# A change to a kernel

A Trainium2 kernel in Tile for eight cores. Each change is traced through the code before it is run; then its result is given, and at the end why.

## The inputs

From the reference program:

~~~python
D_MODEL = 1024
BATCH = 1
SEQ = 256
DEPTH = 1
CHUNK = 64
ROPE_THETA = 10000.0
NORM_EPS = 1e-6
MLA_HEADS = 8
MLA_Q_LORA = 384
MLA_KV_LORA = 256
MLA_NOPE = 128
MLA_ROPE = 64
MLA_V = 128
MLA_QK = MLA_NOPE + MLA_ROPE
MLA_Q_BLOCK = 128
DSA_HEADS = 8
DSA_HEAD_DIM = 128
IDX_HEADS = 8
IDX_HEAD_DIM = 64
IDX_ROPE = 32
DSA_TOPK_MAX = 256
DSA_Q_BLOCK = 16
N_BRANCHES = 2
IN_SPLIT_SIZES = (
    MLA_Q_LORA,
    MLA_KV_LORA,
    MLA_ROPE,
    3 * DSA_HEADS * DSA_HEAD_DIM,
    IDX_HEADS * IDX_HEAD_DIM,
    IDX_HEAD_DIM,
    IDX_HEADS,
    N_BRANCHES * D_MODEL,
)
D_IN = (MLA_Q_LORA + MLA_KV_LORA + MLA_ROPE + 3 * DSA_HEADS * DSA_HEAD_DIM
        + IDX_HEADS * IDX_HEAD_DIM + IDX_HEAD_DIM + IDX_HEADS + N_BRANCHES * D_MODEL)
N_EXPERTS = 32
MOE_TOP_K = 4
D_EXPERT = 1024
SWIGLU_LIMIT = 7.0
SWIGLU_ALPHA = 1.702
MOE_BLOCK = 128
kernel_name = "hybrid_mla_dsa_gated_moe_block"
_drawn_inputs = setup_float32
def setup_float32(seed: int = 0) -> dict:
    key = jax.random.key(0)
    ks = jax.random.split(key, 20)
    def w(k, shape, fan_in):
        return jax.random.normal(k, shape, jnp.float32) * (fan_in ** -0.5)
    def gain(k, shape):
        return 1.0 + 0.05 * jax.random.normal(k, shape, jnp.float32)
    def bias(k, shape, scale=0.01):
        return scale * jax.random.normal(k, shape, jnp.float32)
    L = DEPTH
    return {
        "x": jax.random.normal(ks[0], (BATCH, SEQ, D_MODEL), jnp.float32),
        "norm_attn_g": gain(ks[1], (L, D_MODEL)),
        "w_in": w(ks[2], (L, D_MODEL, D_IN), D_MODEL),
        "q_lora_g": gain(ks[3], (L, MLA_Q_LORA)),
        "kv_lora_g": gain(ks[4], (L, MLA_KV_LORA)),
        "w_uq": w(ks[5], (L, MLA_Q_LORA, MLA_HEADS * MLA_QK), MLA_Q_LORA),
        "w_uk": w(ks[6], (L, MLA_KV_LORA, MLA_HEADS * MLA_NOPE), MLA_KV_LORA),
        "w_uv": w(ks[7], (L, MLA_KV_LORA, MLA_HEADS * MLA_V), MLA_KV_LORA),
        "w_o_mla": w(ks[8], (L, MLA_HEADS * MLA_V, D_MODEL), MLA_HEADS * MLA_V),
        "w_o_dsa": w(ks[9], (L, DSA_HEADS * DSA_HEAD_DIM, D_MODEL), DSA_HEADS * DSA_HEAD_DIM),
        "b_gate": bias(ks[10], (L, N_BRANCHES * D_MODEL), 0.1),
        "w_out": w(ks[11], (L, D_MODEL, D_MODEL), D_MODEL),
        "norm_ffn_g": gain(ks[12], (L, D_MODEL)),
        "w_router": w(ks[13], (L, D_MODEL, N_EXPERTS), D_MODEL),
        "b_router": bias(ks[14], (L, N_EXPERTS)),
        "w_gate_up": w(ks[15], (L, N_EXPERTS, D_MODEL, 2 * D_EXPERT), D_MODEL),
        "b_gate_up": bias(ks[16], (L, N_EXPERTS, 2 * D_EXPERT)),
        "w_down": w(ks[17], (L, N_EXPERTS, D_EXPERT, D_MODEL), D_EXPERT),
        "b_down": bias(ks[18], (L, N_EXPERTS, D_MODEL)),
        "norm_final_g": gain(ks[19], (D_MODEL,)),
    }
def setup_float32(seed=0):
    import zlib
    import numpy as np
    out = dict(_drawn_inputs(seed))
    spreads = {}
    factors = {'q_lora_g': 2.893, 'b_gate_up': 8.0, 'b_down': 8.0}
    for name, (base, spread) in spreads.items():
        noise = np.random.default_rng([zlib.crc32(name.encode()), seed]).standard_normal(out[name].shape)
        drawn = base * np.exp(spread * noise) if base else spread * noise
        out[name] = __import__('jax').numpy.asarray(drawn.astype(out[name].dtype))
    for name, factor in factors.items():
        out[name] = (out[name] * factor).astype(out[name].dtype)
    return out
def setup_inputs():
    return {k: jnp.asarray(v).astype(jnp.bfloat16) for k, v in setup_float32(0).items()}
~~~

## The kernel

This version passes the check below. Parts that the changes do not touch are left out, as marked.

~~~python
import numpy as np
import ml_dtypes
import concourse.bass as bass
import concourse.tile as tile
from concourse import mybir
BF = mybir.dt.bfloat16
F32 = mybir.dt.float32
F16 = mybir.dt.float16
AF = mybir.ActivationFunctionType
OP = mybir.AluOpType
AX = mybir.AxisListType
G8 = [list(range(8))]
C8 = ("core_a", "core_b", "hbm")
EPS = 1e-6
NEG_MASK = -1e30
REPL = -3e38
OFF = -1e9
CAP = 64
NPS = 6
MAGIC = float(0x5F3759DF - (1 << 22))
NSLOT = 28
def input_shard_spec():
# ... lines 23 to 35 left out
def _tables():
    def cs(rot, rows):
        half = rot // 2
        inv = (10000.0 ** (-np.arange(half, dtype=np.float32) / half)).astype(np.float32)
        ang = np.arange(256, dtype=np.float32)[None, :] * inv[:, None]
        c = np.ones((rows, 256), np.float32)
        s = np.zeros((rows, 256), np.float32)
        c[:half] = np.cos(ang)
        c[half:rot] = np.cos(ang)
        s[:half] = np.sin(ang)
        s[half:rot] = np.sin(ang)
        return c, s
    def perm(rot, rows):
        half = rot // 2
        m = np.zeros((rows, rows), np.float32)
        for i in range(half):
            m[i + half, i] = -1.0
            m[i, i + half] = 1.0
        return m
    ident = np.eye(128, dtype=np.float32)
# ... lines 56 to 65 left out
    iota = np.tile(np.concatenate([np.arange(64), np.arange(64)])[None].astype(np.float32), (128, 1))
# ... lines 67 to 71 left out
    z = np.zeros((64, 256), np.float32)
    mid = np.concatenate([ident, pI, np.concatenate([cI, cI]), np.concatenate([sI, sI])], 1)
    rot = np.concatenate([ident, pD, pM, cD, sD, np.concatenate([cM, z]), np.concatenate([sM, z])], 1)
    late = np.concatenate([tri, iota, sel, sel4], 1)
    bf = ml_dtypes.bfloat16
    return ident.astype(bf), mid, rot.astype(np.float16), late.astype(bf)
def kernel(tc, ins, outs):
    nc = tc.nc
    pe, act, dve, pool_e, sp = nc.tensor, nc.scalar, nc.vector, nc.gpsimd, nc.sync
    SYNC = mybir.DependencyInfo(mybir.DependencyClass.Sync, mybir.DependencyReason.DATA)
    out = outs[0]
    x_d = ins["x"][0]
    w_in = ins["w_in"][0]
    id_np, cf_np, cr_np, cl_np = _tables()
    id_d = nc.inline_tensor(id_np, name="const_ident")
    cf_d = nc.inline_tensor(cf_np, name="const_mid")
    cr_d = nc.inline_tensor(cr_np, name="const_rot")
    cl_d = nc.inline_tensor(cl_np, name="const_late")
    pid = nc.partition_id()
    import contextlib
    with contextlib.ExitStack() as st:
        cp = st.enter_context(tc.sbuf_pool(name="keep", bufs=1))
        def T(shape, dt, name):
            return cp.tile(shape, dt, name=name)
        ex1 = T([128, 8, 256], BF, "ex1")
        ex2 = T([128, 8, 256], F16, "ex2")
        ex3 = T([128, 8, 256], F16, "ex3")
        ob_all = T([128, 8, 256], F16, "ob_all")
        PW = 196
        xg_all = T([128, 8, 2, PW], BF, "xg_all")
        qi_all = ex1
        mg_all = ex1[:].bitcast(F16)
        l_all = ex2[0:98, :, :]
        a2a = ex2[:].bitcast(BF).rearrange("p a b -> p (a b)")
        oa_all = ex3
        fin_all = ex3[:].bitcast(BF)
        bufs = [ex1, ex2, ex3, ob_all, xg_all]
        cc = st.enter_context(tc.collective(replica_groups=G8, shared_outs=[b[:] for b in bufs], sems=8))
        sem_i = [0]
        def bcast(dst, src, **kw):
            s = cc.sems[sem_i[0]]
            sem_i[0] += 1
            inc = cc.remote_dma_broadcast_einops(dst, src, remote_sem=s, **kw)
            cc.wait_inc(s, inc, acquire=[dst])
        def newton(eng, tl, y, half, tmp):
            I32 = mybir.dt.int32
            if eng is pool_e:
                eng.tensor_scalar(y.bitcast(I32), half.bitcast(I32), -0.5, MAGIC, op0=OP.mult, op1=OP.add)
                for _ in range(2):
                    eng.tensor_tensor(tmp, y, y, op=OP.mult)
                    eng.tensor_tensor(tmp, tmp, half, op=OP.mult)
                    eng.tensor_scalar(tmp, tmp, -1.0, 1.5, op0=OP.mult, op1=OP.add)
                    eng.tensor_tensor(y, y, tmp, op=OP.mult)
                return
            eng.tensor_scalar(y.bitcast(I32), half.bitcast(I32), -0.5, MAGIC, op0=OP.mult, op1=OP.add)
            for _ in range(2):
                eng.tensor_tensor(tmp, y, y, op=OP.mult)
                eng.tensor_tensor(tmp, tmp, half, op=OP.mult)
                eng.scalar_tensor_tensor(y, tmp, -1.5, y, op0=OP.add, op1=OP.mult)
        wpool = st.enter_context(tc.sbuf_pool(name="wstream", bufs=NSLOT))
        b1_cm = tc.sbuf_pool(name="b1", bufs=1)
        b1 = b1_cm.__enter__()
        a_cm = tc.sbuf_pool(name="pa_", bufs=1)
        ap0 = a_cm.__enter__()
        def B(shape, dt, name):
            return b1.tile(shape, dt, name=name)
        def A(shape, dt, name):
            return ap0.tile(shape, dt, name=name)
        def wcols(c0, n):
            return w_in[:, c0:c0 + n].rearrange("(k p) n -> p k n", p=128)
        def wdyn(base, n):
            return w_in[:, bass.ds(pid * n + base, n)].rearrange("(k p) n -> p k n", p=128)
        stream = []
        WP = []
        def throttle(d):
            if len(stream) >= 3:
                tc.add_manual_dep(d.ins, stream[-3].ins.name, SYNC, reason="throttle")
            stream.append(d)
        xt = [A([128, 1024], BF, f"x{t}") for t in range(2)]
        ident_t = T([128, 128], BF, "ident")
        ident = ident_t[:]
        ga8 = B([8, 128], BF, "ga8")
        wI = A([128, 8, 136], BF, "wI")
# ... lines 155 to 161 left out
        sp.dma_start(out=xt[0][:], in_=x_d[0:128, :])
        act.dma_start(out=xt[1][:], in_=x_d[128:256, :])
        sp.dma_start(out=ident, in_=id_d[:, :])
        act.dma_start(out=ga8[:], in_=ins["norm_attn_g"][0].rearrange("(k p) -> k p", p=128))
        sp.dma_start(out=wI[:, :, 0:64], in_=wdyn(3776, 64))
        act.dma_start(out=wI[:, :, 64:136], in_=wcols(4288, 72))
        sp.dma_start(out=cf[:], in_=cf_d[:, :])
        identf, permI, cosI, sinI = cf[:, 0:128], cf[:, 128:256], cf[:, 256:512], cf[:, 512:768]
        pool_e.memset(wL[:, :, 48:64], 0.0)
        sp.dma_start(out=wL[:, :, 0:48], in_=wdyn(0, 48))
        sp.dma_start(out=wL[:, :, 64:96], in_=wdyn(384, 32))
        pool_e.memset(lg[:], 0.0)
        sp.dma_start(out=lg[0:48, :], in_=ins["q_lora_g"][0][bass.ds(pid * 48, 48)].rearrange("(p o) -> p o", o=1))
        sp.dma_start(out=lg[64:96, :], in_=ins["kv_lora_g"][0][bass.ds(pid * 32, 32)].rearrange("(p o) -> p o", o=1))
        throttle(sp.dma_start(out=wV[:], in_=wdyn(704 + 2048, 128)))
        for j in range(2):
            throttle(sp.dma_start(out=wQK[:, :, j, :], in_=wdyn(704 + 1024 * j, 128)))
        NCL = 128 + 128 + 64 + 256 * 4
        cl = B([128, NCL], F16, "cl")
        throttle(sp.dma_start(out=cl[:], in_=cr_d[:, :]))
        o = [0]
        def cut(n):
            o[0] += n
            return cl[:, o[0] - n:o[0]]
        identh, permD, permM = cut(128), cut(128), cut(64)
        cosD, sinD, cosM, sinM = cut(256), cut(256), cut(256), cut(256)
        cl2 = T([128, 352], BF, "cl2")
        tri, iota, selc, selc4 = cl2[:, 0:128], cl2[:, 128:256], cl2[:, 256:320], cl2[:, 320:352]
        throttle(sp.dma_start(out=wR[:], in_=wcols(640, 64)))
        for j in range(2):
            throttle(sp.dma_start(out=wG[:, :, j, :], in_=wdyn(4360 + 1024 * j, 128)))
        stg = B([128, 128], BF, "stg")
        pool_e.memset(stg[:], 0.0)
        sp.dma_start(out=stg[72:74, :], in_=ins["b_gate"][0].rearrange("(j n) -> j n", j=2)[:, bass.ds(pid * 128, 128)])
        sp.dma_start(out=stg[0:8, :], in_=ins["norm_ffn_g"][0].rearrange("(k p) -> k p", p=128))
        sp.dma_start(out=stg[8:72, :], in_=ins["b_gate_up"][0].rearrange("e (j p) -> (e j) p", p=128))
        sp.dma_start(out=stg[74:75, :], in_=ins["norm_ffn_g"][0][bass.ds(pid * 128, 128)].rearrange("(o p) -> o p", o=1))
        wuq = B([48, 8, 192], BF, "wuq")
        throttle(sp.dma_start(out=wuq[:], in_=ins["w_uq"][0].rearrange("(r p) n -> p r n", p=48)))
        wukv = B([96, 8, 2, 128], BF, "wukv")
        sp.dma_start(out=wukv[64:96, :, 0, :], in_=ins["w_uk"][0].rearrange("(r p) n -> p r n", p=32))
        sp.dma_start(out=wukv[64:96, :, 1, :], in_=ins["w_uv"][0].rearrange("(r p) n -> p r n", p=32))
        woa = B([128, 8, 128], BF, "woa")
        wob = B([128, 8, 128], BF, "wob")
        wou = B([128, 8, 128], BF, "wou")
        xc = B([128, 2, 128], BF, "xc")
        sp.dma_start(out=xc[:], in_=x_d[:, bass.ds(pid * 128, 128)].rearrange("(t p) n -> p t n", p=128))
        wr = B([128, 32], BF, "wr")
        sp.dma_start(out=wr[:], in_=ins["w_router"][0])
        brb = B([128, 32], BF, "brb")
        sp.dma_start(out=brb, in_=ins["b_router"][0:1, :].to_broadcast([128, 32]))
        bdn = T([128, 1024], BF, "bdn")
        pool_e.memset(bdn[:], 0.0)
        gfin = T([128, 256], BF, "gfin")
        def load_piece(i):
            e, j = divmod(i, 12)
            w = wpool.tile([128, 2048], BF, tag="w", name=f"w{i}")
            if j < 8:
                c0 = (j % 2) * 1024 + (j // 2) * 256
                src = ins["w_gate_up"][0, e][:, c0:c0 + 256].rearrange("(k p) n -> p k n", p=128)
                dst = w[:].rearrange("p (k n) -> p k n", k=8)
            else:
                r0 = (j - 8) * 256
                src = ins["w_down"][0, e][r0:r0 + 256, :].rearrange("(k p) n -> p k n", p=128)
                dst = w[:].rearrange("p (k n) -> p k n", k=2)
            throttle(sp.dma_start(out=dst, in_=src))
            WP.append(dst)
        for i in range(NSLOT):
            load_piece(i)
            if i == 3:
                throttle(sp.dma_start(out=woa[:], in_=ins["w_o_mla"][0].rearrange("(r p) n -> p r n", p=128)))
                throttle(sp.dma_start(out=wob[:], in_=ins["w_o_dsa"][0].rearrange("(r p) n -> p r n", p=128)))
                throttle(sp.dma_start(out=wou[:], in_=ins["w_out"][0].rearrange("(r p) n -> p r n", p=128)))
                sp.dma_start(out=bdn[0:4, :], in_=ins["b_down"][0])
                sp.dma_start(out=cl2[:], in_=cl_d[:, :])
            if i == 6:
                for q in range(4):
                    sp.dma_start(out=gfin[q * 32:(q + 1) * 32, :], in_=ins["norm_final_g"][q * 256:(q + 1) * 256].rearrange("(o n) -> o n", o=1).to_broadcast([32, 256]))
        maskc = B([128, 256], BF, "maskc")
        pool_e.memset(maskc[:], 0.0)
        pool_e.memset(maskc[0:64, 192:256], NEG_MASK)
        blk = B([96, 98], BF, "blk")
        pool_e.memset(blk[:], 0.0)
        pool_e.memset(blk[0:48, 96:97], 1.0)
        pool_e.memset(blk[64:96, 97:98], 1.0)
        ones = T([128, 128], BF, "ones")
        pool_e.memset(ones[:], 1.0)
        selres = T([128, 2, 32], BF, "selres")
        pool_e.memset(selres[:], 0.0)
        sumsel = B([98, 2], F16, "sumsel")
        lgf = B([96, 1], F32, "lgf")
        gat = B([128, 8], F32, "gat")
        gfn = T([128, 8], F32, "gfn")
        gownf = B([128, 1], F32, "gownf")
        bgf = B([128, 2], F32, "bgf")
        wrf = B([128, 32], F32, "wrf")
        bguf = T([128, 4, 16], F32, "bguf")
        blk4 = T([128, 128], F32, "blk4")
        onesrow = T([128, 4, CAP], BF, "onesrow")
        with tc.psum_pool(name="ps", bufs=NPS) as pp, tc.psum_pool(name="pst", bufs=2) as pt:
            E = mybir.EngineType
            ms_cm = tc.manual_schedule(engines={E.PE, E.Activation, E.DVE, E.Pool})
            ms_cm.__enter__()
            ap = b1
            wk = tc.sbuf_pool(name="wk", bufs=2)
            wk_cm, wk = wk, wk.__enter__()
            def PS(name, dt=F32, n=512):
                return pp.tile([128, n], dt, tag="mm", name=name)
            def PT(name):
                return pt.tile([128, 1024], BF, tag="tp", name=name)
            hT = ap0.tile([128, 8, 256], BF, name="hT")
            hL = ap0.tile([128, 8, 256], BF, name="hL")
            xf = [xt[t][:].bitcast(F32) for t in range(2)]
            tI, m1f, m2f = xf[0][:, 0:256], xf[0][:, 256:512], xf[1][:, 0:256]
            rb = ap.tile([128, 256], F32, name="rb")[:]
            hLf = hL[:].rearrange("p a b -> p (a b)").bitcast(F32)
            ss = ap.tile([128, 2], F32, name="ss")
            rs = ap.tile([128, 2], F32, name="rs")
            hms = ap.tile([128, 2], F32, name="hms")
            ntm = ap.tile([128, 2], F32, name="ntm")
            identk = ap.tile([128, 128], F32, name="identk")
            tps = [(PT if i < 2 else (lambda n: PS(n, BF, 1024)))(f"tp{i}") for i in range(4)]
            def xT(k):
                return tps[k // 2][:, k % 2 * 256:(k % 2 + 1) * 256]
            act.activation(hL[:, 4:8, :].rearrange("p a b -> p (a b)"), xt[0][:], AF.Square, accum_out=ss[:, 0:1])
            tg = PS("tg", BF, 1024)
            pe.transpose(tg[:, 0:8], ga8[:], ident[0:8, 0:8])
# ... lines 289 to 313 left out
            def headw(t):
                for k in range(8):
                    pe.matmul(psW[:, t * 8:t * 8 + 8], hT[:, k, t * 128:(t + 1) * 128], wI[:, k, 128:136], start=(k == 0), stop=False)
                    pe.matmul(psW[:, t * 8:t * 8 + 8], hL[:, k, t * 128:(t + 1) * 128], wI[:, k, 128:136], start=False, stop=(k == 7))
# ... lines 318 to 324 left out
            qi = ap.tile([128, 256], BF, name="qi")
# ... lines 326 to 329 left out
            widx = ap.tile([128, 2, 8], F32, name="widx")
            dve.tensor_copy(widx[:], psW[:, 0:16].rearrange("p (t r) -> p t r", t=2))
            hN = hT[:].bitcast(F16)
            def norm_h(ks):
                for k in ks:
                    dve.scalar_tensor_tensor(hN[:, k, :], xT(k), gat[:, k:k + 1], rb, op0=OP.mult, op1=OP.mult)
            kih = ap.tile([128, 256], BF, name="kih")
            kil = ap.tile([128, 256], BF, name="kil")
# ... lines 338 to 342 left out
            norm_h(order[2:8])
            def proj(ps, w, m, part=slice(0, 8)):
                for i, k in list(enumerate(order))[part]:
                    pe.matmul(ps[0:m, 0:256], w(k), hN[:, k, :], start=(i == 0), stop=(i == 7))
            def across(src, idf, name):
                ps = PS(name)
                for t in range(2):
                    pe.matmul(ps[:, t * 128:(t + 1) * 128], src[:, t:t + 1].to_broadcast([128, 128]), idf, start=True, stop=True)
                return ps
# ... lines 352 to 354 left out
            work = [ap.tile([128, 128], F32, name="work0"), ap.tile([128, 256], F32, name="work1")]
            rls = [cf[:, 256:768], xf[0], hLf[:, 0:512], hLf[:, 512:1024]]
            def raw(t, r0, n, rl):
                nk = 128 * (t + 1)
                ps = PS("psi")
                for i in range(n):
                    dst = ps[:, i * nk:(i + 1) * nk]
                    pe.matmul(dst, qi_all[:, r0 + i, t * 128:(t + 1) * 128], kih[:, 0:nk], start=True, stop=False)
                    pe.matmul(dst, qi_all[:, r0 + i, t * 128:(t + 1) * 128], kil[:, 0:nk], start=False, stop=True)
                act.activation(rl, ps[:], AF.Relu)
                return [rl[:, i * nk:(i + 1) * nk] for i in range(n)]
            def accum(g, r1, r0):
                for i in range(4):
                    r = 4 * g + i
                    for t, rl in ((1, r1), (0, r0)):
                        nk = 128 * (t + 1)
                        prev = maskc[:, 256 - nk:256] if r == 0 else work[t][:]
                        dve.scalar_tensor_tensor(work[t][:], rl[i], widx[:, t, r:r + 1], prev, op0=OP.mult, op1=OP.add)
            pool_e.tensor_copy(lgf[:], lg[:])
            psL = PS("psL")
            lsb = ap.tile([98, 256], F16, name="lsb")
            sqL = ap.tile([96, 256], BF, name="sqL")
# ... lines 377 to 390 left out
            v_d = ap.tile([128, 2, 128], F16, name="v_d")
            qT = ap.tile([128, 256], F16, name="qT")
            kT = ap.tile([128, 256], F16, name="kT")
            krT = ap.tile([64, 256], F16, name="krT")
            def rope(ps, sc, n, perm, cos, sin, dst):
                tt = wk.tile([128, 256], F16, tag="tt", name="tt")
                m1 = wk.tile([128, 256], F16, tag="m1", name="m1")
                m2 = wk.tile([128, 256], F16, tag="m2", name="m2")
                act.activation(tt[0:n, :], ps[0:n, 0:256], AF.Copy, scale=sc)
                pool_e.tensor_tensor(m1[0:n, :], tt[0:n, :], cos, op=OP.mult)
                def fin():
                    rp = PS("rp")
                    pe.matmul(rp[0:n, 0:256], perm, tt[0:n, :], start=True, stop=True)
                    act.copy(m2[0:n, :], rp[0:n, 0:256])
                    pool_e.tensor_tensor(m2[0:n, :], m2[0:n, :], sin, op=OP.mult)
                    pool_e.tensor_tensor(dst, m1[0:n, :], m2[0:n, :], op=OP.add)
# ... lines 407 to 426 left out
            gts = [ap.tile([128, 256], F32, name=f"gt{j}") for j in range(2)]
# ... lines 428 to 432 left out
            a_cm.__exit__(None, None, None)
            wk_cm = tc.sbuf_pool(name="wk2", bufs=2, reuse_waits="tile")
            wk = wk_cm.__enter__()
            b2_cm = tc.sbuf_pool(name="b2", bufs=1, reuse_waits="tile")
            ap = b2_cm.__enter__()
            m8 = [ap.tile([128, 8, 8], F32, name=f"m8_{t}") for t in range(2)]
            selb = [ap.tile([128, 128 * (t + 1)], BF, name=f"selb{t}") for t in range(2)]
            fill = []
            def rounds(rr):
                for i in rr:
                    for t in (1, 0):
                        dve.max(m8[t][:, i, :], work[t][:])
                        if fill:
                            fill.pop(0)()
                    for t in (1, 0):
                        dve.match_replace(work[t][:], m8[t][:, i, :], work[t][:], REPL)
                        if fill:
                            fill.pop(0)()
            rtok = ap.tile([128, 2, 2], F32, name="rtok")
            hmr = ap.tile([128, 2, 2], F32, name="hmr")
            ntr = ap.tile([128, 2, 2], F32, name="ntr")
            qnT = ap.tile([128, 256], F16, name="qnT")
            knT = ap.tile([128, 256], F16, name="knT")
            qrT = ap.tile([64, 256], F16, name="qrT")
            tqr = ap.tile([64, 256], F16, name="tqr")
            rps = ap.tile([64, 256], F16, name="rps")
            v_m = ap.tile([128, 2, 128], F16, name="v_m")
            rqs = ap.tile([128, 2], F32, name="rqs")
            rkb = ap.tile([128, 256], F32, name="rkb")
            qm1 = ap.tile([64, 256], F16, name="qm1")
            qm2 = ap.tile([64, 256], F16, name="qm2")
# ... lines 464 to 488 left out
            def scale_sum(j, n):
                return lambda: dve.tensor_scalar(hmr[:, j, :], pv[:, j, :], 0.5 / n, 0.5 * EPS, op0=OP.mult, op1=OP.add)
# ... lines 491 to 510 left out
            class Attend:
                def __init__(self, scores, v, name, scale=None):
                    self.scores, self.v, self.name, self.scale = scores, v, name, scale
                    self.oT = ap.tile([128, 256], F16, name=f"oT{name}")
                    self.st = [None, None]
                def top(self, t):
                    nk = 128 * (t + 1)
                    nme = f"{self.name}{t}"
                    ps = PS("s" + nme)
                    self.scores(t, ps[:, 0:nk], nk)
                    nm = ap.tile([128, 1], F32, name="nm" + nme)
                    dve.tensor_reduce(nm[:], ps[:, 0:nk], axis=AX.X, op=OP.max, negate=True)
                    sc = 1.0
                    if self.scale is not None:
                        sc = self.scale[:, t:t + 1]
                        dve.tensor_tensor(nm[:], nm[:], sc, op=OP.mult)
                    p = ap.tile([128, 256], F16, name="p" + nme)
                    rsum = ap.tile([128, 1], F32, name="rsum" + nme)
                    act.activation(p[:, 0:nk], ps[:, 0:nk], AF.Exp, bias=nm[:], scale=sc, accum_out=rsum[:])
                    self.st[t] = (p, rsum)
                def norm(self, t):
                    nk = 128 * (t + 1)
                    nme = f"{self.name}{t}"
                    p, rsum = self.st[t]
                    ri = ap.tile([128, 1], F32, name="ri" + nme)
                    dve.reciprocal(ri[:], rsum[:])
                    dve.tensor_scalar(p[:, 0:nk], p[:, 0:nk], ri[:], None, op0=OP.mult)
                def out(self, t):
                    nk = 128 * (t + 1)
                    p, _ = self.st[t]
                    tp = PT("tpp")[:].bitcast(F16)
                    for kt in range(t + 1):
                        pe.transpose(tp[:, kt * 128:(kt + 1) * 128], p[:, kt * 128:(kt + 1) * 128], identh)
                    pT = ap.tile([128, 256], F16, name=f"pT{self.name}{t}")
                    act.copy(pT[:, 0:nk], tp[:, 0:nk])
                    po = PS("po")
                    for kt in range(t + 1):
                        pe.matmul(po[:, 0:128], self.v[:, kt, :], pT[:, kt * 128:(kt + 1) * 128], start=(kt == 0), stop=(kt == t))
                    act.copy(self.oT[:, t * 128:(t + 1) * 128], po[:, 0:128])
            def s_mla(t, ps, nk):
                pe.matmul(ps, qnT[:, t * 128:(t + 1) * 128], knT[:, 0:nk], start=True, stop=False)
                pe.matmul(ps, qrT[:, t * 128:(t + 1) * 128], krT[:, 0:nk], start=False, stop=False)
                pe.matmul(ps, ident, maskc[:, 256 - nk:256], start=False, stop=True)
            def s_dsa(t, ps, nk):
                pe.matmul(ps, qT[:, t * 128:(t + 1) * 128], kT[:, 0:nk], start=True, stop=False)
                pe.matmul(ps, ident, selb[t][:], start=False, stop=True)
            ma = Attend(s_mla, v_m, "a", scale=rqs)
            da = Attend(s_dsa, v_d, "b")
            ma.top(1)
            rounds(range(7, 8))
            ma.top(0)
            for t in (1, 0):
                dve.tensor_scalar(selb[t][:], work[t][:], -1e35, OFF, op0=OP.is_gt, op1=OP.mult)
            ma.norm(1)
            ma.out(1)
            da.top(1)
            ma.norm(0)
            da.top(0)
            ma.out(0)
            bcast(oa_all[:], ma.oT[:], repeat="R p f -> S p R f")
            da.norm(1)
            da.out(1)
            tg2 = PT("tg2")
            pe.transpose(tg2[:, 0:128], stg[:], ident)
            da.norm(0)
            da.out(0)
            bcast(ob_all[:], da.oT[:], repeat="R p f -> S p R f")
            act.activation(bgf[:], tg2[:, 72:74], AF.Copy, scale=0.5)
            act.copy(gownf[:], tg2[:, 74:75])
            for j in range(2):
                act.activation(gts[j][:], gts[j][:], AF.Tanh, scale=0.5, bias=bgf[:, j:j + 1])
            pool_e.tensor_scalar(wrf[:], wr[:], gownf[:], None, op0=OP.mult)
            xcT = ap.tile([128, 256], F32, name="xcT")
            tpx = PT("tpx")
            for t in range(2):
                pe.transpose(tpx[:, t * 128:(t + 1) * 128], xc[:, t, :], ident)
            act.copy(xcT[:], tpx[:, 0:256])
            act.copy(gfn[:], tg2[:, 0:8])
            tv = tg2[:, 8:72].rearrange("p (e j) -> p e j", e=4)
            act.copy(bguf[:, :, 0:8], tv[:, :, 0:8])
            act.activation(bguf[:, :, 8:16], tv[:, :, 8:16], AF.Copy, bias=1.0)
            us = [ap.tile([128, 256], F32, name=f"u{j}") for j in range(2)]
            for j, (w, src) in enumerate(((woa, oa_all), (wob, ob_all))):
                ps = PS("psy")
                for r in range(8):
                    pe.matmul(ps[:, 0:256], w[:, r, :], src[:, r, :], start=(r == 0), stop=(r == 7))
                dve.scalar_tensor_tensor(us[j][:], gts[j][:], 1.0, ps[:, 0:256], op0=OP.add, op1=OP.mult)
            mgT = ap.tile([128, 256], F16, name="mgT")
            dve.tensor_tensor(mgT[:], us[0][:], us[1][:], op=OP.add)
            bcast(mg_all, mgT[:], repeat="R p f -> S p R f")
            pay = ap.tile([128, 2, PW], BF, name="pay")
            hi, lo = pay[:, :, 128:161], pay[:, :, 162:195]
            stat = ap.tile([128, 2], F32, name="stat")
            pool_e.memset(pay[:, :, 161:162], 0.0)
            pool_e.memset(pay[:, :, 195:196], 0.0)
            psT = PS("psx2T")
            for r in range(8):
                pe.matmul(psT[:, 0:256], wou[:, r, :], mg_all[:, r, :], start=(r == 0), stop=(r == 7))
            x2T = ap.tile([128, 256], F32, name="x2T")
            dve.scalar_tensor_tensor(x2T[:], psT[:, 0:256], 0.5, xcT[:], op0=OP.mult, op1=OP.add)
            psl = PS("psl")
            for t in range(2):
                ps = PS("psx2")
                for r in range(8):
                    pe.matmul(ps[:, 0:128], mg_all[:, r, t * 128:(t + 1) * 128], wou[:, r, :], start=(r == 0), stop=(r == 7))
                dve.scalar_tensor_tensor(pay[:, t, 0:128], ps[:, 0:128], 0.5, xc[:, t, :], op0=OP.mult, op1=OP.add)
                jk = wk.tile([128, 256], BF, tag="tt", name="jk")
                act.activation(jk[:, 0:128], pay[:, t, 0:128], AF.Square, accum_out=stat[:, t:t + 1])
            for t in range(2):
                pe.matmul(psl[:, t * 32:(t + 1) * 32], x2T[:, t * 128:(t + 1) * 128], wrf[:], start=True, stop=True)
            plv = psl[:, 0:64].rearrange("p (t e) -> p t e", t=2)
            act.copy(hi[:, :, 0:32], plv)
            dve.tensor_copy(hi[:, :, 32], stat[:])
            dve.tensor_tensor(lo[:, :, 32], stat[:], hi[:, :, 32], op=OP.subtract)
            dve.tensor_tensor(lo[:, :, 0:32], plv, hi[:, :, 0:32], op=OP.subtract)
            bcast(xg_all[:], pay[:], repeat="R p t f -> S p R t f")
            pool_e.tensor_copy(blk4[:].rearrange("p (q m) -> p q m", q=4), selc4.unsqueeze(1).to_broadcast([128, 4, 32]))
            for e in range(4):
                pool_e.tensor_scalar(onesrow[:, e, :], ident[:, e:e + 1].to_broadcast([128, CAP]), 2.0, None, op0=OP.mult)
            for t in range(2):
                pool_e.tensor_copy(selres[:, t, t * 16:(t + 1) * 16], ident_t[:, bass.ds(pid * 16, 16)])
            psr = PS("psr")
            for t in range(2):
                for r in range(8):
                    pe.matmul(psr[:, t * 68:(t + 1) * 68], ident, xg_all[:, r, t, 128:196], start=(r == 0), stop=(r == 7))
            prv = psr[:, 0:136].rearrange("p (t h e) -> p t h e", t=2, h=2)
            red = ap.tile([128, 2, 34], F32, name="red")
            act.copy(red[:], prv[:, :, 0, :])
            dve.tensor_tensor(red[:], red[:], prv[:, :, 1, :], op=OP.add)
            rst = ap.tile([128, 2], F32, name="rst")
            hm2 = ap.tile([128, 2], F32, name="hm2")
            nt2 = ap.tile([128, 2], F32, name="nt2")
            dve.tensor_scalar(hm2[:], red[:, :, 32], 0.5 / 1024, 0.5 * EPS, op0=OP.mult, op1=OP.add)
            newton(dve, ap, rst[:], hm2[:], nt2[:])
            lgt = ap.tile([128, 2, 32], F32, name="lgt")
            wrk = ap.tile([128, 2, 32], F32, name="wrk")
            mx8 = ap.tile([128, 2, 8], F32, name="mx8")
            ex = ap.tile([128, 2, 32], F32, name="ex")
            msk = ap.tile([128, 2, 32], BF, name="msk")
            gte = ap.tile([128, 2, 32], F32, name="gte")
            nmx = ap.tile([128, 2], F32, name="nmx")
            gs = ap.tile([128, 2], F32, name="gs")
            for t in range(2):
                dve.scalar_tensor_tensor(lgt[:, t, :], red[:, t, 0:32], rst[:, t:t + 1], brb, op0=OP.mult, op1=OP.add)
            for t in range(2):
                dve.max(mx8[:, t, :], lgt[:, t, :])
# ... lines 657 to 660 left out
            g4 = cp.tile([128, 2, 4], F32, name="g4")
            m4 = ap.tile([128, 2, 4], BF, name="m4")
            r4 = ap.tile([128, 2, 4], F32, name="r4")
            dve.tensor_copy(m4[:], msk[:, :, bass.ds(pid * 4, 4)])
            psp = PS("psp")
            pe.matmul(psp[:, 0:4], tri, m4[:, 0, :], start=True, stop=True)
            pe.matmul(psp[:, 4:8], ones[:], m4[:, 0, :], start=True, stop=False)
            pe.matmul(psp[:, 4:8], tri, m4[:, 1, :], start=False, stop=True)
            for t in range(2):
                dve.tensor_scalar(r4[:, t, :], m4[:, t, :], rst[:, t:t + 1], None, op0=OP.mult)
            pos = ap.tile([128, 2, 4], F32, name="pos")
            dve.tensor_copy(pos[:], psp[:, 0:8].rearrange("p (t e) -> p t e", t=2))
            gm = ap.tile([128, 2, 4, CAP], BF, name="gm")
            am = cp.tile([128, 2, 4, 128], BF, name="am")
            for e in range(4):
                for t in range(2):
                    (dve if e < 3 else pool_e).tensor_scalar(gm[:, t, e, :], iota[:, 0:CAP], pos[:, t, e:e + 1], r4[:, t, e:e + 1], op0=OP.is_equal, op1=OP.mult)
            xe = cp.tile([128, 8, 4 * CAP], BF, name="xe")
            for k in range(8):
# ... lines 680 to 682 left out
                if k % 2 == 0:
                    dve.tensor_scalar(xe[:, k, :], ps[:, 0:256], gfn[:, k:k + 1], None, op0=OP.mult)
                else:
                    act.activation(xe[:, k, :], ps[:, 0:256], AF.Copy, scale=gfn[:, k:k + 1])
            dve.tensor_scalar(nmx[:], mx8[:, :, 0], -1.0, None, op0=OP.mult)
            for t in range(2):
                act.activation(ex[:, t, :], lgt[:, t, :], AF.Exp, bias=nmx[:, t:t + 1])
                dve.scalar_tensor_tensor(gte[:, t, :], ex[:, t, :], 1.0, msk[:, t, :], op0=OP.mult, op1=OP.mult, accum_out=gs[:, t:t + 1])
            gr = ap.tile([128, 2], F32, name="gr")
            dve.reciprocal(gr[:], gs[:])
            for t in range(2):
                dve.tensor_scalar(g4[:, t, :], gte[:, t, bass.ds(pid * 4, 4)], gr[:, t:t + 1], 0.5, op0=OP.mult, op1=OP.mult)
            cm = cp.tile([128, 4, 256], BF, name="cm")
            for e in range(4):
# ... lines 697 to 700 left out
            wk_cm.__exit__(None, None, None)
        b1_cm.__exit__(None, None, None)
        payo_cm = tc.sbuf_pool(name="payo", bufs=1, reuse_waits="tile")
        cp_payo = st.enter_context(payo_cm)
        with tc.psum_pool(name="ph", bufs=3) as ph, tc.psum_pool(name="py", bufs=1) as py, \
                tc.psum_pool(name="pa", bufs=1) as pa, tc.sbuf_pool(name="mw", bufs=2, reuse_waits="tile") as mw:
            payo = cp_payo.tile([128, 2, 2, 512], BF, name="payo")
            acc = [[pa.tile([128, 512], F32, name=f"acc{t}{h}") for h in range(2)] for t in range(2)]
            for e in range(4):
                def more(n):
                    while len(WP) < min(48, NSLOT + e * 12 + n):
                        load_piece(len(WP))
                actT = mw.tile([128, 8, CAP], BF, tag="actT", name="actT")
                for j in range(2):
                    hp = ph.tile([128, 8, CAP], F32, tag="hp", name="hp")
                    for i in (0, 1, 4, 5, 2, 3, 6, 7):
                        pc = WP[e * 12 + 4 * j + 2 * (i % 4 // 2) + i // 4]
                        c0 = (i % 2) * 128
                        for k in range(8):
                            pe.matmul(hp[:, i, :], pc[:, k, c0:c0 + 128], xe[:, k, e * CAP:(e + 1) * CAP], start=(k == 0), stop=(k == 7))
                    more(4 * j + 4)
                    gg = mw.tile([128, 4, CAP], BF, tag="gg", name="gg")
                    ll = mw.tile([128, 4, CAP], BF, tag="ll", name="ll")
                    th = mw.tile([128, 4, CAP], BF, tag="th", name="th")
                    dve.tensor_tensor(gg[:], hp[:, 0:4, :], bguf[:, e, j * 4:j * 4 + 4].unsqueeze(2).to_broadcast([128, 4, CAP]), op=OP.add)
                    dve.tensor_scalar(gg[:], gg[:], 7.0, None, op0=OP.min)
                    dve.tensor_tensor(ll[:], hp[:, 4:8, :], bguf[:, e, 8 + j * 4:12 + j * 4].unsqueeze(2).to_broadcast([128, 4, CAP]), op=OP.add)
                    dve.tensor_scalar(ll[:], ll[:], 8.0, -6.0, op0=OP.min, op1=OP.max)
                    act.activation(th[:], gg[:], AF.Tanh, scale=0.851)
                    dve.scalar_tensor_tensor(th[:], th[:], 1.0, gg[:], op0=OP.add, op1=OP.mult)
                    dve.tensor_tensor(actT[:, j * 4:j * 4 + 4, :], th[:], ll[:], op=OP.mult)
                if e == 0:
                    tpc = py.tile([128, 512], F32, tag="yp", name="tpc")
                    tpv = tpc[:].bitcast(BF)
                    for ee in range(4):
                        for t in range(2):
                            pe.transpose(tpv[:, ee * 256 + t * 128:ee * 256 + (t + 1) * 128], am[:, t, ee, :], ident)
                    act.copy(cm[:].rearrange("p e n -> p (e n)"), tpv)
                yp = py.tile([128, 512], F32, tag="yp", name="yp")
                for h in range(2):
                    pe.matmul(yp[h * 64:(h + 1) * 64, :], onesrow[:, e, :], bdn[:, h * 512:(h + 1) * 512], start=True, stop=False)
                for i in range(8):
                    for h in range(2):
                        pe.matmul(yp[h * 64:(h + 1) * 64, :], actT[:, i, :], WP[e * 12 + 8 + i // 2][:, i % 2, h * 512:(h + 1) * 512], start=False, stop=(i == 7))
                more(8 + 4)
                ys = mw.tile([128, 512], BF, tag="ys", name="ys")
                act.copy(ys[:], yp[:])
                for t in range(2):
                    for h in range(2):
                        pe.matmul(acc[t][h][:], cm[h * 64:(h + 1) * 64, e, t * 128:(t + 1) * 128], ys[h * 64:(h + 1) * 64, :], start=(e == 0), stop=(e == 3))
            for t in range(2):
                dve.tensor_copy(payo[:, t, 0, :], acc[t][0][:])
                act.copy(payo[:, t, 1, :], acc[t][1][:])
        bcast(a2a, payo[:].rearrange("p t h n -> p (t h n)"), rearrange="R (S a) f -> S (R a) f")
        with tc.psum_pool(name="pf", bufs=1) as pf, tc.sbuf_pool(name="fw", bufs=1) as fw:
            fp = pf.tile([128, 256], F32, name="fp")
            for t in range(2):
                for q in range(4):
                    pe.matmul(fp[q * 32:(q + 1) * 32, :], selres[:, t, :], xg_all[:, 2 * q:2 * q + 2, t, 0:128], start=(t == 0), stop=False)
            for t in range(2):
                for q in range(4):
                    pe.matmul(fp[q * 32:(q + 1) * 32, :], selc[:, t * 32:(t + 1) * 32], a2a[:, t * 1024 + q * 256:t * 1024 + (q + 1) * 256], start=False, stop=(t == 1))
            fss = fw.tile([128, 1], F32, name="fss")
            fj = fw.tile([128, 256], BF, name="fj")
            act.activation(fj[:], fp[:], AF.Square, accum_out=fss[:])
            fs = pf.tile([128, 1], F32, name="fs")
            pe.matmul(fs[:], blk4[:], fss[:], start=True, stop=True)
            fr = fw.tile([128, 1], F32, name="fr")
            fh = fw.tile([128, 1], F32, name="fh")
            ft = fw.tile([128, 1], F32, name="ft")
            dve.tensor_scalar(fh[:], fs[:], 0.5 / 1024, 0.5 * EPS, op0=OP.mult, op1=OP.add)
            newton(dve, fw, fr[:], fh[:], ft[:])
            fo = fw.tile([128, 256], BF, name="fo")
            dve.scalar_tensor_tensor(fo[:], fp[:], fr[:], gfin[:], op0=OP.mult, op1=OP.mult)
            bcast(fin_all, fo[:], repeat="R p f -> S p R f")
            ov = out[0].rearrange("(t r a) (q n) -> q t a r n", t=2, r=8, q=4)
            for q in range(4):
                for t in range(2):
                    p0 = q * 32 + t * 16
                    (sp if t == 0 else act).dma_start(out=ov[q, t], in_=fin_all[p0:p0 + 16, :, :])
~~~

## The check

Each version is built for the chip and then run in the instruction-level simulator with its race detector on. The run must end, and the outputs must be finite and agree with the reference within bounds. A version can fail by a data race, a semaphore race, a deadlock, NaN or inf, wrong values, a read of memory that it has not written, or a refusal by the build. The simulator fills memory that was never written with NaN and refuses most reads of bytes that still belong to an earlier tile. Tile gives a tile its slot at its first write; tiles of one tag take their slots in the order in which the code first writes them, while other ready work may be reordered; a deadlock over slots is found when the kernel is built. The race detector takes semaphore waits and drains, with what follows from them, as order. Queue order serves between TensorE's matmuls and transposes, except in the row-tile case below; on another engine it does not order a compute instruction's write after an earlier compute instruction's read, whatever the distance. It also counts as data races, when nothing orders them, two engines on one PSUM bank and 32-partition quadrant, reads included; two matmuls from different row tiles of one tiling mode into one bank and quadrant; and two Pool instructions in which different Q7 cores both read or both write the same 16 partitions, the cores being counted from each operand's start partition. A wait on an engine's compute instruction covers its earlier compute instructions. Most reads of SBUF or PSUM bytes last written under another tensor's name are refused, padding included.

## Change 1, to the kernel above

~~~diff
--- before.py
+++ after.py
@@ -106,13 +106,17 @@
         oa_all = ex3
         fin_all = ex3[:].bitcast(BF)
         bufs = [ex1, ex2, ex3, ob_all, xg_all]
-        cc = st.enter_context(tc.collective(replica_groups=G8, shared_outs=[b[:] for b in bufs], sems=8))
+        cc = st.enter_context(tc.collective(replica_groups=G8, shared_outs=[b[:] for b in bufs], sems=11))
         sem_i = [0]
         def bcast(dst, src, **kw):
             s = cc.sems[sem_i[0]]
             sem_i[0] += 1
             inc = cc.remote_dma_broadcast_einops(dst, src, remote_sem=s, **kw)
             cc.wait_inc(s, inc, acquire=[dst])
+        epst = T([128, 1], F32, "epst")
+        dve.memset(epst[:], EPS)
+        lnw = T([128, 1], F32, "lnw")
+        act.activation(lnw[:], epst[:], AF.Tanh)
         def newton(eng, tl, y, half, tmp):
             I32 = mybir.dt.int32
             if eng is pool_e:
@@ -220,6 +224,10 @@
                 c0 = (j % 2) * 1024 + (j // 2) * 256
                 src = ins["w_gate_up"][0, e][:, c0:c0 + 256].rearrange("(k p) n -> p k n", p=128)
                 dst = w[:].rearrange("p (k n) -> p k n", k=8)
+            elif e == 3:
+                c0 = (j - 8) * 256
+                src = ins["w_down"][0, e][:, c0:c0 + 256].rearrange("(k p) n -> p k n", p=128)
+                dst = w[:].rearrange("p (k n) -> p k n", k=8)
             else:
                 r0 = (j - 8) * 256
                 src = ins["w_down"][0, e][r0:r0 + 256, :].rearrange("(k p) n -> p k n", p=128)
@@ -229,9 +237,9 @@
         for i in range(NSLOT):
             load_piece(i)
             if i == 3:
-                throttle(sp.dma_start(out=woa[:], in_=ins["w_o_mla"][0].rearrange("(r p) n -> p r n", p=128)))
-                throttle(sp.dma_start(out=wob[:], in_=ins["w_o_dsa"][0].rearrange("(r p) n -> p r n", p=128)))
-                throttle(sp.dma_start(out=wou[:], in_=ins["w_out"][0].rearrange("(r p) n -> p r n", p=128)))
+                throttle(sp.dma_start(out=woa[:], in_=ins["w_o_mla"][0].rearrange("(p j) n -> p j n", j=8)))
+                throttle(sp.dma_start(out=wob[:], in_=ins["w_o_dsa"][0].rearrange("(p j) n -> p j n", j=8)))
+                throttle(sp.dma_start(out=wou[:], in_=ins["w_out"][0].rearrange("(p j) n -> p j n", j=8)))
                 sp.dma_start(out=bdn[0:4, :], in_=ins["b_down"][0])
                 sp.dma_start(out=cl2[:], in_=cl_d[:, :])
             if i == 6:
@@ -247,7 +255,6 @@
         ones = T([128, 128], BF, "ones")
         pool_e.memset(ones[:], 1.0)
         selres = T([128, 2, 32], BF, "selres")
-        pool_e.memset(selres[:], 0.0)
         sumsel = B([98, 2], F16, "sumsel")
         lgf = B([96, 1], F32, "lgf")
         gat = B([128, 8], F32, "gat")
@@ -567,14 +574,14 @@
             ma.norm(0)
             da.top(0)
             ma.out(0)
-            bcast(oa_all[:], ma.oT[:], repeat="R p f -> S p R f")
+            bcast(oa_all[:], ma.oT[:], repeat="R (a j) f -> S (R a) j f", sizes={"j": 8})
             da.norm(1)
             da.out(1)
             tg2 = PT("tg2")
             pe.transpose(tg2[:, 0:128], stg[:], ident)
             da.norm(0)
             da.out(0)
-            bcast(ob_all[:], da.oT[:], repeat="R p f -> S p R f")
+            bcast(ob_all[:], da.oT[:], repeat="R (a j) f -> S (R a) j f", sizes={"j": 8})
             act.activation(bgf[:], tg2[:, 72:74], AF.Copy, scale=0.5)
             act.copy(gownf[:], tg2[:, 74:75])
             for j in range(2):
@@ -597,7 +604,7 @@
                 dve.scalar_tensor_tensor(us[j][:], gts[j][:], 1.0, ps[:, 0:256], op0=OP.add, op1=OP.mult)
             mgT = ap.tile([128, 256], F16, name="mgT")
             dve.tensor_tensor(mgT[:], us[0][:], us[1][:], op=OP.add)
-            bcast(mg_all, mgT[:], repeat="R p f -> S p R f")
+            bcast(mg_all, mgT[:], repeat="R (a j) f -> S (R a) j f", sizes={"j": 8})
             pay = ap.tile([128, 2, PW], BF, name="pay")
             hi, lo = pay[:, :, 128:161], pay[:, :, 162:195]
             stat = ap.tile([128, 2], F32, name="stat")
@@ -627,8 +634,11 @@
             pool_e.tensor_copy(blk4[:].rearrange("p (q m) -> p q m", q=4), selc4.unsqueeze(1).to_broadcast([128, 4, 32]))
             for e in range(4):
                 pool_e.tensor_scalar(onesrow[:, e, :], ident[:, e:e + 1].to_broadcast([128, CAP]), 2.0, None, op0=OP.mult)
-            for t in range(2):
-                pool_e.tensor_copy(selres[:, t, t * 16:(t + 1) * 16], ident_t[:, bass.ds(pid * 16, 16)])
+            ewide = ap.tile([128, 384], BF, name="ewide")
+            pool_e.memset(ewide[:], 0.0)
+            pool_e.tensor_copy(ewide[:, 128:256], ident)
+            for t in range(2):
+                pool_e.tensor_copy(selres[:, t, :], ewide[:, bass.ds(pid * 32 + 128 * (1 - t), 32)])
             psr = PS("psr")
             for t in range(2):
                 for r in range(8):
@@ -704,7 +714,7 @@
         cp_payo = st.enter_context(payo_cm)
         with tc.psum_pool(name="ph", bufs=3) as ph, tc.psum_pool(name="py", bufs=1) as py, \
                 tc.psum_pool(name="pa", bufs=1) as pa, tc.sbuf_pool(name="mw", bufs=2, reuse_waits="tile") as mw:
-            payo = cp_payo.tile([128, 2, 2, 512], BF, name="payo")
+            payo = cp_payo.tile([128, 2, 1024], BF, name="payo")
             acc = [[pa.tile([128, 512], F32, name=f"acc{t}{h}") for h in range(2)] for t in range(2)]
             for e in range(4):
                 def more(n):
@@ -735,7 +745,11 @@
                     for ee in range(4):
                         for t in range(2):
                             pe.transpose(tpv[:, ee * 256 + t * 128:ee * 256 + (t + 1) * 128], am[:, t, ee, :], ident)
-                    act.copy(cm[:].rearrange("p e n -> p (e n)"), tpv)
+                    for t in range(2):
+                        act.copy(cm[:, :, t * 128:(t + 1) * 128].rearrange("p e (s a) -> p e s a", a=16),
+                                 tpv.rearrange("p (e s t a) -> p e s t a", e=4, t=2, a=16)[:, :, :, t, :])
+                if e == 3:
+                    break
                 yp = py.tile([128, 512], F32, tag="yp", name="yp")
                 for h in range(2):
                     pe.matmul(yp[h * 64:(h + 1) * 64, :], onesrow[:, e, :], bdn[:, h * 512:(h + 1) * 512], start=True, stop=False)
@@ -747,34 +761,46 @@
                 act.copy(ys[:], yp[:])
                 for t in range(2):
                     for h in range(2):
-                        pe.matmul(acc[t][h][:], cm[h * 64:(h + 1) * 64, e, t * 128:(t + 1) * 128], ys[h * 64:(h + 1) * 64, :], start=(e == 0), stop=(e == 3))
-            for t in range(2):
-                dve.tensor_copy(payo[:, t, 0, :], acc[t][0][:])
-                act.copy(payo[:, t, 1, :], acc[t][1][:])
-        bcast(a2a, payo[:].rearrange("p t h n -> p (t h n)"), rearrange="R (S a) f -> S (R a) f")
+                        pe.matmul(acc[t][h][:], cm[h * 64:(h + 1) * 64, e, t * 128:(t + 1) * 128], ys[h * 64:(h + 1) * 64, :], start=(e == 0), stop=False)
+            act.activation(lnw[:], th[:, 0, 0:1], AF.Square)
+            act.activation(lnw[:], lnw[:], AF.Sqrt)
+            a2v = a2a.rearrange("p (t n) -> p t n", t=2)
+            for c in range(4):
+                cs = slice(c * 256, (c + 1) * 256)
+                yp = py.tile([128, 512], F32, tag="yp", name="yp")
+                for h in range(2):
+                    n0 = c * 256 + h * 128
+                    pe.matmul(yp[h * 64:(h + 1) * 64, 0:128], onesrow[:, 3, :], bdn[:, n0:n0 + 128], start=True, stop=False)
+                for i in range(8):
+                    for h in range(2):
+                        pe.matmul(yp[h * 64:(h + 1) * 64, 0:128], actT[:, i, :], WP[44 + c][:, i, h * 128:(h + 1) * 128], start=False, stop=(i == 7))
+                ys = mw.tile([128, 512], BF, tag="ys", name="ys")
+                act.copy(ys[:, 0:128], yp[:, 0:128])
+                for t, h in ((0, 0), (1, 1), (0, 1), (1, 0)):
+                    n0 = c % 2 * 256 + h * 128
+                    pe.matmul(acc[t][c // 2][:, n0:n0 + 128], cm[h * 64:(h + 1) * 64, 3, t * 128:(t + 1) * 128], ys[h * 64:(h + 1) * 64, 0:128], start=False, stop=True)
+                dve.tensor_copy(payo[:, 0, cs], acc[0][c // 2][:, c % 2 * 256:c % 2 * 256 + 256])
+                act.copy(payo[:, 1, cs], acc[1][c // 2][:, c % 2 * 256:c % 2 * 256 + 256])
+                bcast(a2v[:, :, cs], payo[:, :, cs], rearrange="R (S a) t f -> S (R a) t f")
         with tc.psum_pool(name="pf", bufs=1) as pf, tc.sbuf_pool(name="fw", bufs=1) as fw:
             fp = pf.tile([128, 256], F32, name="fp")
             for t in range(2):
                 for q in range(4):
                     pe.matmul(fp[q * 32:(q + 1) * 32, :], selres[:, t, :], xg_all[:, 2 * q:2 * q + 2, t, 0:128], start=(t == 0), stop=False)
-            for t in range(2):
-                for q in range(4):
-                    pe.matmul(fp[q * 32:(q + 1) * 32, :], selc[:, t * 32:(t + 1) * 32], a2a[:, t * 1024 + q * 256:t * 1024 + (q + 1) * 256], start=False, stop=(t == 1))
+            for q in range(4):
+                for t in range(2):
+                    pe.matmul(fp[q * 32:(q + 1) * 32, :], selc[:, t * 32:(t + 1) * 32], a2v[:, t, q * 256:(q + 1) * 256], start=False, stop=(t == 1))
             fss = fw.tile([128, 1], F32, name="fss")
             fj = fw.tile([128, 256], BF, name="fj")
             act.activation(fj[:], fp[:], AF.Square, accum_out=fss[:])
             fs = pf.tile([128, 1], F32, name="fs")
             pe.matmul(fs[:], blk4[:], fss[:], start=True, stop=True)
             fr = fw.tile([128, 1], F32, name="fr")
-            fh = fw.tile([128, 1], F32, name="fh")
-            ft = fw.tile([128, 1], F32, name="ft")
-            dve.tensor_scalar(fh[:], fs[:], 0.5 / 1024, 0.5 * EPS, op0=OP.mult, op1=OP.add)
-            newton(dve, fw, fr[:], fh[:], ft[:])
+            act.activation(fr[:], fs[:], AF.Sqrt, scale=1.0 / 1024, bias=epst[:])
+            dve.reciprocal(fr[:], fr[:])
             fo = fw.tile([128, 256], BF, name="fo")
             dve.scalar_tensor_tensor(fo[:], fp[:], fr[:], gfin[:], op0=OP.mult, op1=OP.mult)
             bcast(fin_all, fo[:], repeat="R p f -> S p R f")
-            ov = out[0].rearrange("(t r a) (q n) -> q t a r n", t=2, r=8, q=4)
+            ov = out[0].rearrange("(r a) (q n) -> q a r n", r=8, q=4)
             for q in range(4):
-                for t in range(2):
-                    p0 = q * 32 + t * 16
-                    (sp if t == 0 else act).dma_start(out=ov[q, t], in_=fin_all[p0:p0 + 16, :, :])
+                (sp if q % 2 == 0 else act).dma_start(out=ov[q], in_=fin_all[q * 32:(q + 1) * 32, :, :])
~~~

### Trace

1. The diff, in order.
- `sems=8` becomes `sems=11`.
- New keep tiles `epst` and `lnw`, one DVE memset and one ACT Tanh.
- Pieces 44 to 47 (expert 3 of `w_down`) are loaded as 256-column blocks.
- `woa`, `wob` and `wou` are loaded as "(p j) n".
- The `selres` memset goes.
- The oa, ob and mg broadcasts spread R and a over partitions.
- `selres` is built from a new tile `ewide` [128, 384].
- `payo` becomes [128, 2, 1024].
- The `cm` evacuation permutes tokens.
- Expert 3 leaves the main loop by `break`; a loop over `c` computes it in four column chunks into `acc`, with four a2a broadcasts.
- The tail uses Sqrt and reciprocal, and eight output DMAs become four.

2. Semaphores. Is 11 enough? One a2a call became four, so the eight uses the old constant allowed become 8 - 1 + 4 = 11. `sem_i` gives each call its own entry, so no semaphore carries two transfers. The count fits exactly.

3. `epst` is fully written by `dve.memset(epst[:], EPS)` before Tanh reads it and before `bias=epst[:]`. `lnw` is written by Tanh, then by Square of `th[:, 0, 0:1]`, then by Sqrt in place. The argument of Sqrt is a square, hence not negative. No NaN arises here.

4. Expert 3 weights. Does row order still match `actT`? Old: piece 8 + i//2, sub-row i%2, so row (i//2)*256 + (i%2)*128 + p = i*128 + p. New: "(k p) n" with k = i gives i*128 + p. For c = 0, i = 0 and for c = 3, i = 7 the columns are c*256 + h*128 on, equal to the bias slice `n0`. Loading ends in e = 1: `more(8)` reaches 28 + 12 + 8 = 48, so pieces 44 to 47 take the slots of pieces 16 to 19, whose matmuls stand just above that call. The skipped `more(12)` of e = 3 would load nothing.

5. Branch outputs. Rank R's row a*8 + j lands at partition R*16 + a, index j. The weight at partition P, index j is row P*8 + j = R*128 + a*8 + j. Both contractions therefore pair the right rows; `mg_all` with `wou` is the same. Source and destination both hold 128*256 elements in the order a, j, f. The Trainium skill warns of SBUF patterns whose later dimension steps partitions; here the source is 128 consecutive partitions and each destination 16 consecutive ones, so such a step is not required. How the helper forms it is not printed.

6. `selres`. Are all bytes written without the memset? Both t copies write `selres[:, t, :]`, all 32 columns. The dynamic start is pid*32 + 128*(1-t); the largest end is 224 + 128 + 32 = 384, the width of `ewide`. `ewide` is zeroed whole and then given `ident` at 128:256. A one appears where pid*32 + col = 128*t + p, which selects token pid*32 + col. All three Pool steps start at partition 0, so each core keeps its own 16 partitions.

7. Token permutation. `cm` column t*128 + s*16 + a takes transpose column s*32 + t*16 + a; 4*8*2*16 = 1024. Row (S, a) of `payo` for t goes to core S, which gets token S*32 + t*16 + a. `selc` puts that on row t*16 + a, agreeing with `selres`. The output "(r a) (q n)" with a = 32 writes token R*32 + row. Consistent throughout. The strided 16-bit reads of `tpv` are PSUM reads, legal at element alignment.

8. `acc` accumulation, e = 0 to 2. `acc[t][h]` is written with `cm[h*64:(h+1)*64, ...]`, K = 64. So `acc[t][0]` receives row tile 0 only, and `acc[t][1]` row tile 64 only. The four tiles are [128, 512] F32, one bank each.

9. Expert 3, c = 0: the target is `acc[t][c // 2]` = `acc[t][0]` for either h. The order `((0, 0), (1, 1), (0, 1), (1, 0))` gives:
- row tile 0 into `acc[0][0]`, columns 0:128;
- row tile 64 into `acc[1][0]`, columns 128:256;
- row tile 64 into `acc[0][0]`, columns 128:256;
- row tile 0 into `acc[1][0]`, columns 0:128.
The first and third have M = 128, so both cover all four quadrants of one bank, from different row tiles of the same 64-row mode. Disjoint columns do not help, since the rule is by bank and quadrant.

10. Does anything order the first before the third? Only the second stands between. It shares the third's row tile, which orders second before third, but it is in another row tile than the first, so no chain runs from first to third. All four need just `ys` and `cm`; no other engine works between them, so no wait falls there. The Trainium skill says that different row tiles cannot access the same bank at once, and that software must synchronise them. Tile gives two TensorE instructions queue order only, which is not enough across row tiles. The pair second and fourth on `acc[1][0]` is equally open.

11. Across chunks: c = 1 again uses `acc[0][0]`, but its `ys` copy waits on `yp` matmuls issued after c = 0's products, and that wait covers the earlier ones. The step from e = 2 to c = 0 closes the same way. At c = 2 the targets become `acc[t][1]`, and c = 3 repeats the pattern. Only the pairs inside a chunk are unordered, in all four chunks.

12. Do the accumulation bits survive? No expert 3 product has start set, and the e = 0 products set bits on all 512 columns, so the later ones add. The values would be right if ordered. The evacuations use separate banks for DVE (`acc[0]`) and ACT (`acc[1]`); the next chunk's writes to those banks are serialised by Tile's bank tracking.

13. Chunked a2a: each sends `payo[:, :, cs]` after both copies into `cs`, to its own columns of `a2v`. The next chunk writes other columns, so no reuse hazard appears. Each core sends before waiting, so no cycle arises.

14. Weighing: shapes, tokens, semaphores and first writes agree. The row-tile pair in one bank is in straight-line code on every core, with nothing between to order it, so it is met on every schedule, first at c = 0. The forecast is a data race reported on the `acc` banks.

Verdict before the run: it fails with a data race (chance of passing: 8 in 100).

### Result

The version failed with a data race.

~~~text
concourse.bass_interp.WorkerRaceCondition: Worker process crashed during simulation: 1 (exit code 1), 2 (exit code 1), 3 (exit code 1), 4 (exit code 1), 5 (exit code 1), 6 (exit code 1), 7 (exit code 1), 8 (exit code 1)
Worker 1 raised bass_rust.PsumBankConflict: PSUM bank conflict (core 0): PE WRITE(acc00_1079) and the earlier PE WRITE(acc00_1079) both use PSUM bank 4, partitions 0-31, and nothing orders them: the earlier instruction is PE instruction #1877 and engine PE is only synchronized with PE instructions through #1875. PSUM collision: two Tensor Engine matmuls from different row tiles (stationary operands at SBUF partitions 0 and 64, tiling mode 64x128) write the same PSUM bank quadrant (partitions 0-127 and 0-127) without ordering. The PE array runs different row tiles of one tiling mode concurrentl [cut]
Prior Instruction I-1836 :  PE Matmult wait:S[Activation_88]>=87 out=[dt.float32@acc00_1079_set:[[512, 128], [1, 128]]] in=[dt.bfloat16@ys_1834_set:[[512, 64], [1, 128]], dt.bfloat16@cm_1048_set+768:[[1024, 64], [1, 128]]] start_tensor_calc=False stop_tensor_calc=True tile_size=(64, 128) tile_position=(0, 0) ldweights=False  layer=timed_kernel
Current Instruction I-1838 :  PE Matmult out=[dt.float32@acc00_1079_set+128:[[512, 128], [1, 128]]] in=[dt.bfloat16@ys_1834_set+32768:[[512, 64], [1, 128]], dt.bfloat16@cm_1048_set+66304:[[1024, 64], [1, 128]]] start_tensor_calc=False stop_tensor_calc=True tile_size=(64, 128) tile_position=(64, 0) ldweights=False  update:S[PE_88]+=3 layer=timed_kernel
Prior Instruction Traceback:
File "kernel.py", line 781, in kernel
pe.matmul(acc[t][c // 2][:, n0:n0 + 128], cm[h * 64:(h + 1) * 64, 3, t * 128:(t + 1) * 128], ys[h * 64:(h + 1) * 64, 0:128], start=False, stop=True)
~~~

## Trying a fix

Steps 9 and 10 found it. The printed prior product writes `acc00_1079` from row tile 0 (`tile_position=(0, 0)`), the current one the same bank 4 at +128 from row tile 64; #1877 lies beyond #1875, PE's last synchronised instruction. Both `h` halves should therefore share one row tile.

~~~diff
--- before.py
+++ after.py
@@ -769,15 +769,12 @@
                 cs = slice(c * 256, (c + 1) * 256)
                 yp = py.tile([128, 512], F32, tag="yp", name="yp")
-                for h in range(2):
-                    n0 = c * 256 + h * 128
-                    pe.matmul(yp[h * 64:(h + 1) * 64, 0:128], onesrow[:, 3, :], bdn[:, n0:n0 + 128], start=True, stop=False)
+                pe.matmul(yp[0:64, 0:256], onesrow[:, 3, :], bdn[:, cs], start=True, stop=False)
                 for i in range(8):
-                    for h in range(2):
-                        pe.matmul(yp[h * 64:(h + 1) * 64, 0:128], actT[:, i, :], WP[44 + c][:, i, h * 128:(h + 1) * 128], start=False, stop=(i == 7))
+                    pe.matmul(yp[0:64, 0:256], actT[:, i, :], WP[44 + c][:, i, :], start=False, stop=(i == 7))
                 ys = mw.tile([128, 512], BF, tag="ys", name="ys")
-                act.copy(ys[:, 0:128], yp[:, 0:128])
-                for t, h in ((0, 0), (1, 1), (0, 1), (1, 0)):
-                    n0 = c % 2 * 256 + h * 128
-                    pe.matmul(acc[t][c // 2][:, n0:n0 + 128], cm[h * 64:(h + 1) * 64, 3, t * 128:(t + 1) * 128], ys[h * 64:(h + 1) * 64, 0:128], start=False, stop=True)
+                act.copy(ys[0:64, 0:256], yp[0:64, 0:256])
+                n0 = c % 2 * 256
+                for t in range(2):
+                    pe.matmul(acc[t][c // 2][:, n0:n0 + 256], cm[0:64, 3, t * 128:(t + 1) * 128], ys[0:64, 0:256], start=False, stop=True)
                 dve.tensor_copy(payo[:, 0, cs], acc[0][c // 2][:, c % 2 * 256:c % 2 * 256 + 256])
                 act.copy(payo[:, 1, cs], acc[1][c // 2][:, c % 2 * 256:c % 2 * 256 + 256])
~~~

Each chunk now makes one 256-column product per `acc` bank, always from row tile 0. The earlier row-tile-64 products into `acc[t][1]` are ordered before c = 2 by the wait on the `ys` copy, which follows later `yp` matmuls. Columns, weights and slots keep their pairing, and 256 fp32 columns fit a bank. No tile or semaphore is added. The remaining risk is a hidden fault in the chunked broadcasts, `selres` or the Sqrt tail. Chance of passing: 82 in 100.

The patched version stopped with an error in the simulator.

~~~text
concourse.bass_interp.WorkerFailure: Worker process crashed during simulation: 1 (exit code 1), 2 (exit code 1), 3 (exit code 1), 4 (exit code 1), 5 (exit code 1), 6 (exit code 1), 7 (exit code 1), 8 (exit code 1)
Worker 1 raised RuntimeError: I-1845: start=False matmul into acc00_1079 outside an open accumulation group in that PSUM bank (none started, already stopped, or the data belongs to another group): missing start=True?
(The other workers' errors are in this exception's `raised`, and on stderr.)
~~~

### A second try, on top of the first

The row-tile race is gone; the first patch fell short because it kept a second fault that the race hid. The new message says that I-1845, a `start=False` matmul into `acc00_1079`, finds no open group in its bank. Change 1 wrote every expert 3 product as `start=False, stop=True`. The e = 0 products open `acc[0][0]` over 512 columns, the c = 0 product stops that group, and c = 1 goes on in the same bank. All four `acc` tiles meet this, c = 3 included. Dropping the first stop would make the evacuation read a group still open. A repair must close experts 0 to 2 at e = 2, save their sums in fp32, give each chunk product its own group, and add on evacuation. VectorE takes both adds, with one PSUM input each.

~~~diff
--- before.py
+++ after.py
@@ -716,4 +716,5 @@
                 tc.psum_pool(name="pa", bufs=1) as pa, tc.sbuf_pool(name="mw", bufs=2, reuse_waits="tile") as mw:
             payo = cp_payo.tile([128, 2, 1024], BF, name="payo")
+            part = cp_payo.tile([128, 2, 1024], F32, name="part")
             acc = [[pa.tile([128, 512], F32, name=f"acc{t}{h}") for h in range(2)] for t in range(2)]
             for e in range(4):
@@ -762,5 +763,8 @@
                 for t in range(2):
                     for h in range(2):
-                        pe.matmul(acc[t][h][:], cm[h * 64:(h + 1) * 64, e, t * 128:(t + 1) * 128], ys[h * 64:(h + 1) * 64, :], start=(e == 0), stop=False)
+                        pe.matmul(acc[t][h][:], cm[h * 64:(h + 1) * 64, e, t * 128:(t + 1) * 128], ys[h * 64:(h + 1) * 64, :], start=(e == 0), stop=(e == 2))
+            for h in range(2):
+                dve.tensor_copy(part[:, 0, h * 512:(h + 1) * 512], acc[0][h][:])
+                act.copy(part[:, 1, h * 512:(h + 1) * 512], acc[1][h][:])
             act.activation(lnw[:], th[:, 0, 0:1], AF.Square)
             act.activation(lnw[:], lnw[:], AF.Sqrt)
@@ -776,7 +780,7 @@
                 n0 = c % 2 * 256
                 for t in range(2):
-                    pe.matmul(acc[t][c // 2][:, n0:n0 + 256], cm[0:64, 3, t * 128:(t + 1) * 128], ys[0:64, 0:256], start=False, stop=True)
-                dve.tensor_copy(payo[:, 0, cs], acc[0][c // 2][:, c % 2 * 256:c % 2 * 256 + 256])
-                act.copy(payo[:, 1, cs], acc[1][c // 2][:, c % 2 * 256:c % 2 * 256 + 256])
+                    pe.matmul(acc[t][c // 2][:, n0:n0 + 256], cm[0:64, 3, t * 128:(t + 1) * 128], ys[0:64, 0:256], start=True, stop=True)
+                for t in range(2):
+                    dve.tensor_tensor(payo[:, t, cs], acc[t][c // 2][:, n0:n0 + 256], part[:, t, cs], op=OP.add)
                 bcast(a2v[:, :, cs], payo[:, :, cs], rearrange="R (S a) t f -> S (R a) t f")
         with tc.psum_pool(name="pf", bufs=1) as pf, tc.sbuf_pool(name="fw", bufs=1) as fw:
~~~

Every product now opens and closes its own group, and its start clears only bits over sums already saved in `part`. Tile orders the copies before the products that overwrite those banks, and the fp32 adds keep the values within rounding. `part` takes 8 KiB per partition after `b1` is released, which likely fits. The remaining risk is a fault further on, in the four broadcasts or the tail, that neither run reached. Chance of passing: 82 in 100.

The patched version passed the check.

The run confirms the row-tile repair together with separate groups, not each hunk alone; the patched version was not run on a chip. The patch cures both faults. It gives up the paired 64-partition halves of `yp`, ACT's chunk evacuation and the summing of all four experts in PSUM. "A repair must" is too strong: one group per bank, stopped and evacuated only at c = 1 and at c = 3, would keep to the same rule with two sends instead of four; it was not run. "clears only bits over sums already saved in `part`" is false: c = 1 and c = 3 also clear bits over the preceding product, already in `payo`. "likely fits" guessed at left-out tiles; it fits.

## Why change 1 failed

The deciding rule is in the first message and on the Trainium skill's PSUM page: different row tiles may not access one PSUM bank at once, and queue order does not serve between them. Before the change, `acc[t][h]` in the main loop gave each row tile its own bank.

The second fault has another rule: the simulator takes a `start=False` matmul, called as in this kernel, only while an accumulation group is open where it writes, and its `stop=True` closes the group, also for columns of that bank which the stopping matmul did not write on the same partitions. Other quadrants of the bank keep their own groups: the `h` halves of `yp` and the `q` quarters of `fp` stop one after another in one bank and pass. Before the change each `acc` bank had one start at e = 0 and one stop at e = 3. On trn2 the page gives the stop flag no observable effect, so this rule is the simulator's.

A chip could be harmed by the first fault where the two matmuls overlap in time: the page measured error 1004 for such writes at four or more fp32 columns per matmul, and these write 128.

The trace in hindsight. The forecast was right, by the true cause. Steps 9 and 10 decided it. Recounted: 8 - 1 + 4 = 11 semaphores; 224 + 128 + 32 = 384 columns of `ewide`; 28 + 12 + 8 = 48 pieces; c = 0 targets `acc[0][0]` and `acc[1][0]`.

The first result shows the first pair of step 10. The second pair, on `acc[1][0]`, was not reported; the patched version removes it too. Step 12 looked at the accumulation bits and passed over the group that the simulator follows, so the second fault was not forecast; its claim about the bits was not run on a chip. The patched version keeps the `selres`, token permutation, semaphore and weight hunks, so the check accepts them together. Step 5 left the broadcast helper's descriptors unseen.

To carry over. When a change retargets matmuls whose stationary operands have 64 rows or fewer, accumulating or not, list for each PSUM bank the row tiles that write it; if two of one tiling mode differ in one quadrant, look for a wait or an explicit drain between them, since disjoint columns and issue order do not separate them. List the starts and stops of each bank and quadrant as well: the simulator refuses a `start=False` matmul, called as in this kernel, that comes after the stop there with no new start between.
